# A change to a kernel

A Trainium2 kernel in Tile. Each change is traced through the code before it is run; then its result is given, and at the end why.

## The inputs

From the reference program:

~~~python
D_MODEL = 1024
BATCH = 1
SEQ = 512
DEPTH = 4
N_MIXERS = 3
N_HYENA = (DEPTH + 2) // 3
N_ATTN = (DEPTH + 1) // 3
N_POOL = DEPTH // 3
EPS = 1e-6
HY_ORDER = 2
HY_SHORT = 3
HY_EMB = 33
HY_BANDS = (HY_EMB - 1) // 2
HY_FW = 64
HY_INNER = 2
HY_TARGET = 1e-2
HY_FAST_PCT = 0.3
HY_SLOW_PCT = 1.5
HY_MIN_DECAY = math.log(HY_TARGET) / HY_SLOW_PCT
HY_MAX_DECAY = math.log(HY_TARGET) / HY_FAST_PCT
HEAD_DIM = 64
N_HEADS = D_MODEL // HEAD_DIM
N_KV = N_HEADS // 4
GROUP = N_HEADS // N_KV
WINDOW = 128
BLOCK = 128
REL_BUCKETS = 32
REL_MAX_DIST = 128
POOL_WINDOWS = (2, 4, 8, 16)
POOL_GROUP = D_MODEL // len(POOL_WINDOWS)
D_FF = -(-8 * D_MODEL // (3 * 256)) * 256
kernel_name = 'hybrid_hyena_swa_pool_encoder'
~~~

The reference program's inputs, by name, type and shape:

~~~text
x: float32 [1, 512, 1024]
norm_mix: float32 [4, 1024]
norm_ffn: float32 [4, 1024]
hy_w_in: float32 [2, 1024, 3072]
hy_b_in: float32 [2, 3072]
hy_conv_w: float32 [2, 3, 3072]
hy_conv_b: float32 [2, 3072]
hy_f_w1: float32 [2, 33, 64]
hy_f_b1: float32 [2, 64]
hy_f_wi: float32 [2, 2, 64, 64]
hy_f_bi: float32 [2, 2, 64]
hy_f_w3: float32 [2, 64, 4096]
hy_f_freq: float32 [2, 64]
hy_f_bias: float32 [2, 2, 1024]
hy_w_out: float32 [2, 1024, 1024]
hy_b_out: float32 [2, 1024]
at_w_qkv: float32 [1, 1024, 1536]
at_q_gain: float32 [1, 64]
at_k_gain: float32 [1, 64]
at_sink: float32 [1, 16]
at_w_o: float32 [1, 1024, 1024]
rel_table: float32 [32, 16]
pl_w: float32 [1, 4, 256, 256]
pl_b: float32 [1, 1024]
pl_scale: float32 [1, 1024]
ff_w_gate: float32 [4, 1024, 2816]
ff_w_up: float32 [4, 1024, 2816]
ff_w_down: float32 [4, 2816, 1024]
~~~

## The kernel

This version passes the check below. Parts that the changes do not touch are left out, as marked.

~~~python
import math
from contextlib import ExitStack
import numpy as np
import concourse.bass as bass
import concourse.tile as tile
from concourse import mybir
from concourse.masks import make_identity
F32 = mybir.dt.float32
F32R = mybir.dt.float32r
AF = mybir.ActivationFunctionType
ALU = mybir.AluOpType
AX = mybir.AxisListType
PSUM = bass.MemoryType.PSUM
DRAM = bass.MemoryType.DRAM
P = 128
D = 1024
KD = D // P
L = 512
R = 4
DEPTH = 4
FF = 2816
NF = FF // P
EPS = 1e-6
NB = L // P
NH = 16
HD = 64
NKV = 4
GS = 256
NG = D // GS
HY_EMB = 33
FW = 64
PW = P + 16
NEG = -1e30
WB = (2, 5)
UB = 8
WIDE = [[(1, 1)], [(1, 1)]]
FP = 6000
FA = 100
PI = math.pi
PI_DOWN = 3.1415925
MAGIC = 1.5 * 2.0 ** 23
TURN = (6.28125, 1.93500518798828125e-3, 3.0199159795074593e-07)
def pool_cols(n):
    return max(0, n * P - 8), min(L, n * P + P + 8)
def constants():
    f32 = np.float32
    c = {}
    f = np.arange(P)
    s = np.arange(P)
    fwd = np.zeros((P, 2, R, P))
    inv = np.zeros((P, R, 2, P))
    for r in range(R):
        n = ((2 * f[None, :] + 1) * (4 * s[:, None] + r)) % 2048
        a = n * (PI / 1024)
        fwd[:, 0, r] = np.cos(a)
        fwd[:, 1, r] = np.sin(a)
        inv[:, r, 0] = np.cos(a).T / 512
        inv[:, r, 1] = np.sin(a).T / 512
    c["dft_fwd"] = fwd.astype(f32)
    c["dft_inv"] = inv.astype(f32)
    c["dft_neg"] = np.stack([-fwd[:, 0, 2], -fwd[:, 1, 1], -fwd[:, 1, 2], -fwd[:, 0, 3]], 1).astype(f32)
    cc = np.arange(L)
    tpm = 4 * (cc % P) + cc // P
    bands = (HY_EMB - 1) // 2
    t = (np.arange(L, dtype=f32) / f32(L - 1)).astype(f32)
    ft = np.linspace(1e-4, bands - 1, bands).astype(f32)
    ang = (f32(2.0 * PI / L) * np.arange(L, dtype=f32))[:, None] * ft[None, :]
    z = np.concatenate([t[:, None], np.cos(ang), -np.sin(ang)], axis=1).astype(f32)
    c["zfeat"] = np.ascontiguousarray(z[tpm].T)
    d0, d1 = math.log(1e-2) / 1.5, math.log(1e-2) / 0.3
    deltas = np.abs(np.linspace(d0, d1, D).astype(f32))
    dec = np.exp((-t[:, None] * deltas[None, :]).astype(f32)).astype(f32)
    c["decay"] = np.ascontiguousarray(dec.reshape(P, R, D))
    rel = np.arange(4 * P) - (2 * P - 1)
    n = np.abs(rel)
    nf = np.maximum(n, 1).astype(f32)
    large = 8 + (np.log(nf / f32(8)) / f32(math.log(128 / 8)) * f32(8)).astype(np.int32)
    large = np.minimum(large, 15)
    buck = np.where(rel > 0, 16, 0) + np.where(n < 8, n, large)
    oh = np.zeros((33, 4 * P), f32)
    near = n <= P
    oh[buck[near], np.nonzero(near)[0]] = 1.0
    oh[32, ~near] = NEG
    c["bonehot"] = oh
    pb = np.zeros((P, 4, NB, PW))
    for g, w in enumerate((2, 4, 8, 16)):
        r = w // 2
        tt = np.arange(L)
        cnt = np.minimum(tt + r + 1, L) - np.maximum(tt - r, 0)
        m = (np.abs(tt[:, None] - tt[None, :]) <= r) / cnt[None, :] - np.eye(L)
        for n in range(NB):
            lo, hi = pool_cols(n)
            pb[:, g, n, :hi - lo] = m[n * P:(n + 1) * P, lo:hi]
    c["poolband"] = pb.astype(f32)
    return c
class Kernel:
    def __init__(self, ctx, tc, t, stages=None):
        self.ctx, self.tc, self.nc, self.t = ctx, tc, tc.nc, t
        self.n = 0
        self.stages = stages
        self.rn, self.kd, self.bias = {}, {}, {}
        self.pending = None
        self.hh, self.ready = {}, False
    def nm(self, s):
        self.n += 1
        return f"{s}_{self.n}"
    def tl(self, pool, shape, tag, dt=F32, bufs=None):
        kw = {} if bufs is None else {"bufs": bufs}
        return pool.tile(shape, dt, tag=tag, name=self.nm(tag), **kw)
    def setup(self):
        ctx, tc, nc = self.ctx, self.tc, self.nc
        self.per = per = ctx.enter_context(tc.tile_pool(name="per", bufs=1))
        self.wp = ctx.enter_context(tc.tile_pool(name="wp", bufs=2))
        self.wk = ctx.enter_context(tc.tile_pool(name="wk", bufs=2))
        self.mm = ctx.enter_context(tc.tile_pool(name="mm", bufs=4, space=PSUM))
        self.aux = ctx.enter_context(tc.tile_pool(name="aux", bufs=2, space=PSUM))
        self.dr = ctx.enter_context(tc.tile_pool(name="dr", bufs=1, space=DRAM))
        self.x = [self.tl(per, [P, L], f"x{k}") for k in range(KD)]
        self.ghs = self.tl(per, [P, KD, L], "ghs", F32R)
        self.gls = self.tl(per, [P, KD, L], "gls", F32R)
        self.gh = [self.ghs[:, k] for k in range(KD)]
        self.gl = [self.gls[:, k] for k in range(KD)]
        self.ident = self.tl(per, [P, P], "ident")
        with self.tc.high_priority(offset=10000):
            make_identity(nc, self.ident)
        self.ones = self.tl(per, [P, 1], "ones")
        nc.gpsimd.memset(self.ones, 1.0)
        self.mean1 = self.tl(per, [P, 1], "mean1")
        nc.gpsimd.memset(self.mean1, 1.0 / D)
    def load_x(self):
        nc, t = self.nc, self.t
        with self.tc.tile_pool(name="xin", bufs=1) as xp:
            with self.tc.high_priority(offset=20000):
                xs = [self.tl(xp, [P, R, L], f"xs{h}") for h in range(2)]
                for h in range(2):
                    nc.sync.dma_start(xs[h], t["x"][0].rearrange("(s r) d -> s r d", r=R)[:, :, h * L:(h + 1) * L])
                for k in range(KD):
                    ps = self.tl(self.mm, [P, L], "mm")
                    for r in range(R):
                        nc.tensor.transpose(ps[:, r * P:(r + 1) * P], xs[k // 4][:, r, k % 4 * P:(k % 4 + 1) * P],
                                            self.ident)
                    nc.scalar.copy(self.x[k], ps)
            self.load_vectors(xp)
    def load_vectors(self, xp):
        nc, t, per = self.nc, self.t, self.per
        def table(parts, name, eng=nc.sync):
            rows = sum(a.shape[0] for a in parts)
            stg = self.tl(xp, [P, P], f"s{name}")
            o = 0
            for a in parts:
                eng.dma_start(stg[o:o + a.shape[0]], a)
                o += a.shape[0]
            ps = self.tl(self.mm, [P, L], "mm")
            nc.tensor.transpose(ps[:, :rows], stg[:rows], self.ident[:rows, :rows])
            out = self.tl(per, [P, rows], name)
            nc.scalar.copy(out, ps[:, :rows])
            return out
        v = lambda a: a.rearrange("a (k p) -> (a k) p", p=P)
        with self.tc.high_priority(offset=15000):
# ... lines 160 to 162 left out
        self.g_mix = lambda i, k: va[:, 8 * i + k:8 * i + k + 1]
        self.g_ffn = lambda i, k: va[:, 32 + 8 * i + k:33 + 8 * i + k]
        self.pl_b = va[:, 64:72]
        self.pl_s = va[:, 72:80]
# ... lines 167 to 177 left out
        nc.scalar.mul(self.gq, self.gq, HD ** -0.5)
    def wload(self, w, k0, nk, c0, ncols):
        nc = self.nc
        with self.tc.high_priority(offset=10000):
            raw = self.tl(self.wp, [P, nk, ncols], "raw", bufs=WB[0])
            nc.sync.dma_start(raw, w[k0 * P:(k0 + nk) * P, c0:c0 + ncols].rearrange("(k p) c -> p k c", p=P))
            parts = []
            step = min(nk, 512 // ncols)
            for k in range(0, nk, step):
                hi = self.tl(self.wp, [P, step, ncols], "hi", F32R, bufs=WB[1])
                lo = self.tl(self.wp, [P, step, ncols], "lo", F32R, bufs=WB[1])
                nc.scalar.copy(hi, raw[:, k:k + step])
                nc.vector.tensor_tensor(lo, raw[:, k:k + step], hi.bitcast(F32), op=ALU.subtract)
                parts += [(hi[:, q], lo[:, q]) for q in range(step)]
        return parts
    def mm3(self, ps, ah, al, bh, bl, first, last):
        mm = self.nc.tensor.matmul
        mm(ps, ah, bh, start=first, stop=False)
        mm(ps, ah, bl, start=False, stop=False)
        mm(ps, al, bh, start=False, stop=last)
    def rstd_col(self, order, adder, room):
        nc = self.nc
        ssq = self.tl(self.wk, [P, L], "ssq", bufs=1)
        for k in range(KD):
            if k == 0:
                nc.scalar.activation(ssq, order(self.x[0]), AF.Square)
            else:
                sq = self.tl(self.wk, [P, L], "sq")
                nc.scalar.activation(sq, order(self.x[k]), AF.Square)
                adder.tensor_tensor(ssq, ssq, sq, op=ALU.add)
        ps = self.tl(room, [P, L], room.name)
        for r in range(R):
            nc.tensor.matmul(ps[:, r:r + 1], ssq[:, r * P:(r + 1) * P], self.mean1, start=True, stop=True)
        return self.rsqrt(ps[:, 0:R], [P, R], self.wk)
    def rsqrt(self, ps, shape, pool):
        nc = self.nc
        v, s, r, q = (self.tl(pool, shape, f"rs_{c}") for c in "vsrq")
        nc.vector.tensor_scalar(v, ps, EPS, None, op0=ALU.add)
        nc.scalar.activation(s, v, AF.Sqrt)
        nc.vector.reciprocal(r, s)
        nc.vector.tensor_tensor(q, r, r, op=ALU.mult)
        nc.vector.tensor_tensor(q, q, v, op=ALU.mult)
        nc.vector.tensor_scalar(q, q, -0.5, 1.5, op0=ALU.mult, op1=ALU.add)
        nc.vector.tensor_tensor(r, r, q, op=ALU.mult)
        return r
    @staticmethod
    def natural(a):
        return a.rearrange("p (r s) -> p s r", r=R)
    def rstd_row(self, adder):
        nc = self.nc
        rc = self.rstd_col(lambda a: a, adder, self.mm)
        ps = self.tl(self.mm, [P, L], "mm")
        for r in range(R):
            nc.tensor.matmul(ps[:, r * P:(r + 1) * P], rc[:, r:r + 1].broadcast_to([P, P]), self.ident,
                             start=True, stop=True)
        row = self.tl(self.wk, [P, L], "rstd", bufs=1)
        nc.scalar.copy(row, ps)
        return row
    def gx_split(self, g):
        nc = self.nc
        for k in range(KD):
            nc.scalar.activation(self.gh[k], self.x[k], AF.Copy, scale=g(k))
            nc.vector.scalar_tensor_tensor(self.gl[k], self.x[k], g(k), self.gh[k].bitcast(F32),
                                           op0=ALU.mult, op1=ALU.subtract)
    def ffn(self, i, last):
        nc, t = self.nc, self.t
        wg, wu, wd = t["ff_w_gate"][i], t["ff_w_up"][i], t["ff_w_down"][i]
        self.gx_split(lambda k: self.g_ffn(i, k))
        with self.tc.tile_pool(name=f"ffn{i}", bufs=2) as fp, self.tc.tile_pool(name=f"side{i}", bufs=1) as sp:
            side = self.early(sp)
            hh, hl = [], []
            for j in range(0, NF, 2):
                g = [self.tl(self.mm, [P, L], "mm") for _ in range(2)]
                u2 = self.tl(self.aux, [P, 2, L], "aux")
                u = [u2[:, 0], u2[:, 1]]
                for w, ps in ((wg, g), (wu, u)):
                    for k0 in (0, 4):
                        ws = self.wload(w, k0, 4, j * P, 2 * P)
                        for k in range(4):
                            for e in range(2):
                                c = slice(e * P, (e + 1) * P)
                                self.mm3(ps[e], ws[k][0][:, c], ws[k][1][:, c], self.gh[k0 + k], self.gl[k0 + k],
                                         k0 + k == 0, k0 + k == KD - 1)
                if j == 0:
                    rstd = self.rstd_row(nc.vector)
                else:
                    next(side, None)
                for e in range(2):
                    t1 = self.tl(fp, [P, L], "t1")
                    nc.vector.tensor_tensor(t1, g[e], rstd, op=ALU.mult)
                    nc.scalar.activation(t1, t1, AF.Silu)
                    t2 = self.tl(fp, [P, L], "t2")
                    nc.vector.tensor_tensor(t2, u[e], rstd, op=ALU.mult)
                    nc.vector.tensor_tensor(t2, t1, t2, op=ALU.mult)
                    a = self.tl(fp, [P, L], f"hh{j + e}", F32R, bufs=1)
                    b = self.tl(fp, [P, L], f"hl{j + e}", F32R, bufs=1)
                    nc.scalar.copy(a, t2)
                    nc.vector.tensor_tensor(b, t2, a.bitcast(F32), op=ALU.subtract)
                    hh.append(a)
                    hl.append(b)
            for half in range(2):
                if half == 0:
                    ps = [self.tl(self.mm, [P, L], "mm") for _ in range(4)]
                else:
                    p2 = [self.tl(self.aux, [P, 2, L], "aux") for _ in range(2)]
                    ps = [p2[0][:, 0], p2[0][:, 1], p2[1][:, 0], p2[1][:, 1]]
                for k0 in range(0, NF, 2):
                    ws = self.wload(wd, k0, 2, half * L, L)
                    for k in range(2):
                        for j in range(4):
                            c = slice(j * P, (j + 1) * P)
                            a, b = hh[k0 + k], hl[k0 + k]
                            st, sp = k0 + k == 0, k0 + k == NF - 1
                            if last:
                                self.mm3(ps[j], a[:, c], b[:, c], *ws[k], st, sp)
                            else:
                                self.mm3(ps[j], ws[k][0][:, c], ws[k][1][:, c], a, b, st, sp)
                if not last:
                    for j in range(4):
                        xk = self.x[4 * half + j]
                        nc.vector.tensor_tensor(xk, ps[j], xk, op=ALU.add)
                else:
                    self.store(fp, half, ps)
    def store(self, fp, half, ps):
        nc = self.nc
        ov = self.t["out"][0].rearrange("(s r) d -> s r d", r=R)
        for r in range(R):
            if half == 0:
                pt = self.tl(self.aux, [P, 2, L], "aux")[:, 0]
            else:
                pt = self.tl(self.mm, [P, L], "mm")
            for j in range(4):
# ... lines 310 to 315 left out
    def sine(self, fp, ps, b, fr, m):
        nc = self.nc
        a = self.tl(fp, [m, L], "sa")
        nc.vector.tensor_scalar(a, ps, b, fr, op0=ALU.add, op1=ALU.mult)
# ... lines 320 to 327 left out
        return h
    def filter_features(self, fp, hp, room, s):
        nc, t = self.nc, self.t
        zf = self.tl(fp, [HY_EMB, L], "zf")
# ... lines 332 to 354 left out
        lo = slice(FW, P)
# ... lines 356 to 360 left out
        c0 = o * D + q * GS
# ... lines 362 to 395 left out
    def filter_norm(self, fp, o, rn, ab, mx, fb):
        nc = self.nc
        n = GS // P
        pn = self.tl(self.aux, [P, 2, L], "aux")
        for k in range(n):
            nc.tensor.matmul(pn[:, 0, k:k + 1], mx[:, 0, k * P:(k + 1) * P], self.ones, start=True, stop=True)
        nc.vector.reciprocal(rn[:, o], pn[:, 0, 0:n])
        nc.tensor.matmul(pn[0:1, 1, :GS], self.ones, mx[:, 0], start=True, stop=True)
        t0 = self.tl(fp, [1, GS], "t0", bufs=1)
        nc.vector.tensor_tensor(t0, pn[0:1, 1, :GS], fb, op=ALU.mult)
        nc.vector.tensor_tensor(ab[0:1, 0, 0], ab[0:1, 0, 0], t0, op=ALU.add)
    def filter_spectrum(self, fp, s, o, q, ab, fwd, neg):
        nc = self.nc
        C, S = lambda r: fwd[:, 0, r], lambda r: fwd[:, 1, r]
# ... lines 410 to 413 left out
        for plan in (odd, even):
            ps = self.tl(self.aux, [P, 2, 2, GS], "aux")
            for ty in range(2):
                for e in range(2):
                    for m, (w, r) in enumerate(plan[ty][e]):
                        nc.tensor.matmul(ps[:, ty, e], w, ab[:, r, e], start=m == 0, stop=m == 1)
            parts.append(ps)
        ev = self.tl(fp, [P, 2, 2, GS], "k4", bufs=3)
        nc.scalar.copy(ev, parts[0])
        kd = self.dr.tile([P, 4, 2, GS], F32, tag=f"kd{s}{o}{q}", name=f"kd{s}{o}{q}")
        self.kd[s, o, q] = kd
        for h, op in ((0, ALU.add), (2, ALU.subtract)):
            kt = self.tl(fp, [P, 2, 2, GS], "k4", bufs=3)
            nc.vector.tensor_tensor(kt, parts[1], ev, op=op)
            nc.sync.dma_start(kd[:, h:h + 2], kt)
    def filters(self, s, fp, fwd, neg, ahead):
        nc, t = self.nc, self.t
        self.rn[s] = [self.tl(self.per, [P, 2, GS // P], f"rn{s}{q}") for q in range(NG)]
        units = [(o, q) for q in range(NG) for o in range(2)]
        dec = {}
        def times(o, q):
            if o == 0:
                dec[q] = self.tl(fp, [P, R, GS], "dec", bufs=1)
                nc.sync.dma_start(dec[q], t["decay"][:, :, q * GS:(q + 1) * GS])
            return self.filter_time(fp, s, o, q, self.hh[s], dec[q])
        with self.tc.high_priority(offset=ahead):
            nc.sync.dma_start(neg, t["dft_neg"])
            nc.sync.dma_start(fwd, t["dft_fwd"])
            made = times(*units[0])
        yield
        for n, (o, q) in enumerate(units):
            with self.tc.high_priority(offset=ahead):
                nxt = times(*units[n + 1]) if n + 1 < len(units) else None
                self.filter_norm(fp, o, self.rn[s][q], *made)
                self.filter_spectrum(fp, s, o, q, made[0], fwd, neg)
                made = nxt
            yield
    def hyena(self, s, i):
        nc, t = self.nc, self.t
        with self.tc.tile_pool(name=f"hy{s}", bufs=2) as hp, self.tc.tile_pool(name=f"hc{s}", bufs=1) as h1:
            self.fwd = self.tl(h1, [P, 2, R, P], "fwd")
            self.u = {}
            steps = None
            with ExitStack() as front:
                if s in self.rn:
                    nc.sync.dma_start(self.fwd, t["dft_fwd"])
                else:
                    fp = front.enter_context(self.tc.tile_pool(name=f"fil{s}", bufs=2))
                    f1 = front.enter_context(self.tc.tile_pool(name=f"mlp{s}", bufs=1))
                    with self.tc.high_priority(offset=FP + 10000):
                        for _ in self.filter_features(f1, fp, self.aux, s):
                            pass
                    neg = self.tl(fp, [P, 4, P], "neg", bufs=1)
                    steps = self.filters(s, fp, self.fwd, neg, FP)
                    next(steps)
                with self.tc.high_priority(offset=12000):
                    rstd = self.rstd_row(nc.vector)
                    for k in range(KD):
                        xn = self.tl(self.wk, [P, L], "sq")
                        nc.vector.scalar_tensor_tensor(xn, self.x[k], self.g_mix(i, k), rstd, op0=ALU.mult, op1=ALU.mult)
                        nc.scalar.copy(self.gh[k], xn)
                        nc.vector.tensor_tensor(self.gl[k], xn, self.gh[k].bitcast(F32), op=ALU.subtract)
                if steps:
                    for part, g in ((2, 0), (2, 1), (2, 2), (2, 3), (0, 0), (0, 1), (1, 0), (1, 1)):
                        self.u[part, g] = self.in_proj(hp, s, g, part)
                        next(steps)
            with self.tc.tile_pool(name=f"cv{s}", bufs=2) as cp, self.tc.tile_pool(name=f"z{s}", bufs=1) as zp:
                self.hyena_back(s, hp, cp, zp)
    def hyena_back(self, s, hp, cp, zp):
        nc, t, u = self.nc, self.t, self.u
        self.inv = self.tl(zp, [P, R, 2, P], "inv")
        nc.sync.dma_start(self.inv, t["dft_inv"])
        self.nf = self.tl(zp, [P, 2, 2, P], "nf")
        self.ni = self.tl(zp, [P, 4, P], "ni")
        nc.scalar.mul(self.nf, self.fwd[:, :, 2:4], -1.0)
        for j, (r, e) in enumerate(((1, 1), (2, 0), (2, 1), (3, 0))):
            nc.scalar.mul(self.ni[:, j], self.inv[:, r, e], -1.0)
        def project(part, half):
            for g in (2 * half, 2 * half + 1):
                if (part, g) not in u:
                    u[part, g] = self.in_proj(hp, s, g, part)
        def convolve(o, half):
            src, gate = ((2, 0), (0, 1))[o]
            with self.tc.high_priority(offset=5000):
                self.long_conv(cp, s, o, [(g, u[src, g], u[gate, g]) for g in (2 * half, 2 * half + 1)], (o, half) in WIDE[s])
        def back(half):
            zh = self.tl(zp, [P, 4, L], "zh", F32R)
            zl = self.tl(zp, [P, 4, L], "zl", F32R)
            with self.tc.high_priority(offset=5000):
                for g in range(2):
                    pt = self.tl(self.aux, [P, 2, L], "aux")
                    z = u[1, 2 * half + g]
                    for e in range(GS // P):
                        for r in range(R):
                            nc.tensor.transpose(pt[:, e, r * P:(r + 1) * P], z[:, r, e * P:(e + 1) * P], self.ident)
                    q = slice(2 * g, 2 * g + 2)
                    nc.scalar.copy(zh[:, q], pt)
                    nc.vector.tensor_tensor(zl[:, q], pt, zh[:, q].bitcast(F32), op=ALU.subtract)
            return zh, zl
        if u:
            self.flush()
            convolve(0, 0)
            project(0, 1)
            convolve(1, 0)
            z = back(0)
            self.flush()
            convolve(0, 1)
            project(1, 1)
            self.flush()
            self.out_proj(s, 0, *z)
            convolve(1, 1)
            self.out_proj(s, 1, *back(1))
        else:
            project(2, 0)
            project(0, 0)
            project(1, 0)
            convolve(0, 0)
            project(2, 1)
            convolve(1, 0)
            z = back(0)
            project(0, 1)
            self.flush()
            convolve(0, 1)
            project(1, 1)
            self.flush()
            self.out_proj(s, 0, *z)
            convolve(1, 1)
            self.out_proj(s, 1, *back(1))
    def in_proj(self, hp, s, g, part):
        nc, t = self.nc, self.t
        n = GS // P
        u = self.tl(hp, [P, R, GS], "u", bufs=UB)
        ps = [self.tl(self.mm, [P, L], "mm") for _ in range(n)]
        c0 = part * D + g * GS
        for k0 in (0, 4):
            ws = self.wload(t["hy_w_in"][s], k0, 4, c0, GS)
            for k in range(4):
                for e in range(n):
                    c = slice(e * P, (e + 1) * P)
                    self.mm3(ps[e], ws[k][0][:, c], ws[k][1][:, c], self.gh[k0 + k], self.gl[k0 + k],
                             k0 + k == 0, k0 + k == KD - 1)
        self.flush()
        j0 = c0 // P
        cw = self.hy_cw[s].rearrange("p (j c) -> p j c", j=3)[:, :, j0:j0 + n]
        cb = self.hy_cb(s, j0, j0 + n)
        if part < 2:
            rn = self.rn[s][g][:, part]
            cw0, cb0 = cw, cb
            cw = self.tl(hp, [P, 3, n], "cw")
            cb = self.tl(hp, [P, n], "cb")
            nc.vector.tensor_tensor(cw, cw0, rn.unsqueeze(1).broadcast_to([P, 3, n]), op=ALU.mult)
            nc.vector.tensor_tensor(cb, cb0, rn, op=ALU.mult)
        taps = []
        with self.tc.high_priority(offset=7000):
            for e in range(n):
                p = self.tl(hp, [P, L + 2 * P], "p")
                last = (R - 1) * P
                bias = self.hy_bi(s, j0 + e)
                nc.gpsimd.memset(p[:, 0:1], 0.0)
                nc.gpsimd.memset(p[:, L + 2 * P - 1:], 0.0)
                nc.scalar.activation(p[:, P:L + P], ps[e], AF.Identity, bias=bias)
                nc.scalar.activation(p[:, 1:P], ps[e][:, last:L - 1], AF.Identity, bias=bias)
                nc.scalar.activation(p[:, L + P:L + 2 * P - 1], ps[e][:, 1:P], AF.Identity, bias=bias)
                a = self.tl(hp, [P, L], "a")
                w = lambda q: cw[:, q, e:e + 1]
                nc.scalar.activation(a, p[:, P:L + P], AF.Identity, scale=w(1), bias=cb[:, e:e + 1])
                for q in (0, 2):
                    nc.vector.scalar_tensor_tensor(a, p[:, q * P:q * P + L], w(q), a, op0=ALU.mult, op1=ALU.add)
                taps.append(a)
        self.pending = u, taps
        return u
    def flush(self):
        if not self.pending:
            return
        u, taps = self.pending
        self.pending = None
        nc = self.nc
        with self.tc.high_priority(offset=7000):
            for e, a in enumerate(taps):
                pt = self.tl(self.mm, [P, R, P], "mm")
                for r in range(R):
                    nc.tensor.transpose(pt[:, r], a[:, r * P:(r + 1) * P], self.ident)
                nc.scalar.copy(u[:, :, e * P:(e + 1) * P], pt)
    def long_conv(self, hp, s, o, jobs, wide):
        nc = self.nc
        mm, tt = nc.tensor.matmul, nc.vector.tensor_tensor
        fwd, inv, nf, ni = self.fwd, self.inv, self.nf, self.ni
        chains = []
        for g, u, gate in jobs:
# ... lines 603 to 606 left out
            U = self.tl(hp, [P, 4, 2, GS], "c8")
# ... lines 608 to 633 left out
        for kt, a, b, U, gate in chains:
# ... lines 635 to 660 left out
            tt(gate, y, gate, op=ALU.mult)
    def out_proj(self, s, half, zh, zl):
        nc = self.nc
        for h in range(2):
# ... lines 665 to 677 left out
    def attention(self, i):
        nc, t = self.nc, self.t
        with self.tc.tile_pool(name="att1", bufs=1) as a1:
            self.v = self.tl(a1, [P, NB, NKV * HD], "v")
            self.qT = [self.tl(a1, [P, L], f"qT{j}") for j in range(NH // 2)]
            self.kT = [self.tl(a1, [P, L], f"kT{g}") for g in range(NKV)]
            fwd = self.tl(a1, [P, 2, R, P], "fwd")
            neg = self.tl(a1, [P, 4, P], "neg")
            units = [(g, n, e) for g in range(NKV) for n in range(NB) for e in range(2)]
            made, put = {}, {}
            with ExitStack() as inner:
                ap = inner.enter_context(self.tc.tile_pool(name="att", bufs=2))
                with self.tc.tile_pool(name="qkv", bufs=2) as qp, self.tc.tile_pool(name="mlp1", bufs=1) as m1:
                    for _ in self.early(m1):
                        pass
                    self.bias[0] = [self.load_bias(ap, 0, e) for e in range(2)]
                    for _ in self.qkv(i, qp, a1):
                        for j in range(2):
                            made[j] = self.scores(ap, *units[j])
                fp = inner.enter_context(self.tc.tile_pool(name="fil1", bufs=2))
                steps = self.filters(1, fp, fwd, neg, FA)
                next(steps)
                for j in range(len(units) + 3):
                    if 2 <= j < len(units):
                        made[j] = self.scores(ap, *units[j])
                    if 0 <= j - 2 < len(units):
                        put[j - 2] = self.mix_values(ap, *units[j - 2], *made.pop(j - 2))
                    if 0 <= j - 3:
                        self.put_values(*units[j - 3], put.pop(j - 3))
                    if 0 <= j - 1 < len(units):
                        made[j - 1] = self.turn(ap, *made[j - 1])
                    if j % 4 == 1:
                        next(steps, None)
            self.project(t["at_w_o"][0], self.natural)
    def qkv(self, i, ap, a1):
# ... lines 713 to 721 left out
        for cg in (2, 0, 1):
# ... lines 723 to 763 left out
            for j in range(4):
# ... lines 765 to 769 left out
                else:
                    nc.scalar.activation(kT[j], pt, AF.Copy, scale=self.gk)
    def early(self, pool):
        if not self.ready:
            self.ready = True
            yield from self.bias_rows(pool)
            yield from self.filter_features(pool, self.per, self.mm, 1)
    def bias_rows(self, pool):
# ... lines 778 to 783 left out
        ps = self.tl(self.mm, [P, L], "mm")
# ... lines 785 to 788 left out
        self.rows = self.dr.tile([NH, P, L], F32, tag="rows", name="rows")
# ... lines 790 to 792 left out
    def load_bias(self, ap, g, e):
        bias = self.tl(ap, [P, 2, 3 * P], "bias", bufs=3)
        h0 = 4 * g + 2 * e
        self.nc.gpsimd.dma_start(bias, bass.AP(self.rows.tensor, self.rows.offset + h0 * P * L + P - 1,
                                               [[L - 1, P], [P * L, 2], [1, 3 * P]]))
        return bias
    def scores(self, ap, g, n, e):
# ... lines 800 to 809 left out
        for j in range(2):
# ... lines 811 to 815 left out
            nc.vector.tensor_tensor_reduce(sj[:, :w], ps[:, :w], bias[:, j, b0:b0 + w],
                                           1.0, self.sink[:, h0 + j:h0 + j + 1], ALU.add, ALU.max, m[:, j:j + 1])
            s.append(sj)
        es = self.tl(ap, [P, 2], "es", bufs=4)
        nc.vector.tensor_tensor(es, self.sink[:, h0:h0 + 2], m[:, 0:2], op=ALU.subtract)
        nc.vector.tensor_scalar(m[:, 2:4], m[:, 0:2], -1.0, None, op0=ALU.mult)
        den = self.tl(ap, [P, 2], "den", bufs=4)
        for j in range(2):
            nc.scalar.activation(s[j][:, :w], s[j][:, :w], AF.Exp, bias=m[:, 2 + j:3 + j], accum_out=den[:, j:j + 1])
        nc.scalar.activation(es, es, AF.Exp)
        nc.vector.tensor_tensor(den, den, es, op=ALU.add)
        nc.vector.reciprocal(den, den)
        return kb, s, den
    def turn(self, ap, kb, s, den):
        nc = self.nc
        w = len(kb) * P
        pts, prs = [], []
        for j in range(2):
            pt = self.tl(self.mm, [P, L], "mm")
            for b in range(len(kb)):
                nc.tensor.transpose(pt[:, b * P:(b + 1) * P], s[j][:, b * P:(b + 1) * P], self.ident)
            pr = self.tl(ap, [P, 3 * P], "pr", bufs=4)
            if j:
                nc.scalar.copy(pr[:, :w], pt[:, :w])
            else:
                nc.vector.tensor_copy(pr[:, :w], pt[:, :w])
            pts.append(pt)
            prs.append(pr)
        return kb, pts, prs, den
    def mix_values(self, ap, g, n, e, kb, pts, prs, den):
        nc = self.nc
        o = self.tl(ap, [P, 2, HD], "o", bufs=3)
        for j in range(2):
            out = pts[j][:, 3 * P:3 * P + HD]
            for b, k in enumerate(kb):
                nc.tensor.matmul(out, prs[j][:, b * P:(b + 1) * P], self.v[:, k, g * HD:(g + 1) * HD],
                                 start=b == 0, stop=b == len(kb) - 1)
            nc.scalar.activation(o[:, j], out, AF.Copy, scale=den[:, j:j + 1])
        return o
    def put_values(self, g, n, e, o):
        nc = self.nc
        pt = self.tl(self.mm, [P, L], "mm")
        nc.tensor.transpose(pt[:, :P], o.rearrange("p j d -> p (j d)"), self.ident)
        hi = self.gh[2 * g + e][:, n * P:(n + 1) * P]
        nc.scalar.copy(hi, pt[:, :P])
        nc.vector.tensor_tensor(self.gl[2 * g + e][:, n * P:(n + 1) * P], pt[:, :P], hi.bitcast(F32), op=ALU.subtract)
    def project(self, w, order):
        nc = self.nc
        for j in range(0, KD, 2):
            ps = [self.tl(self.mm, [P, L], "mm") for _ in range(2)]
            for k0 in (0, 4):
                ws = self.wload(w, k0, 4, j * P, 2 * P)
                for k in range(4):
                    for e in range(2):
                        c = slice(e * P, (e + 1) * P)
                        self.mm3(ps[e], ws[k][0][:, c], ws[k][1][:, c], self.gh[k0 + k], self.gl[k0 + k],
                                 k0 + k == 0, k0 + k == KD - 1)
            for e in range(2):
                xk = order(self.x[j + e])
                nc.vector.tensor_tensor(xk, ps[e].rearrange("p (s r) -> p s r", r=R), xk, op=ALU.add)
    def pool(self):
        nc, t = self.nc, self.t
        with self.tc.tile_pool(name="pool", bufs=2) as pp:
            band = self.tl(pp, [P, 4, NB, PW], "band", bufs=1)
            nc.sync.dma_start(band, t["poolband"])
            nat = []
            for k in range(KD):
                xk = self.tl(pp, [P, L], f"nat{k}", bufs=1)
                nc.scalar.copy(xk, self.natural(self.x[k]))
                nat.append(xk)
            xt = []
            for n in range(NB):
                ps = self.tl(self.aux, [P, D], "aux")
                for k in range(KD):
                    nc.tensor.transpose(ps[:, k * P:(k + 1) * P], nat[k][:, n * P:(n + 1) * P], self.ident)
                sq = self.tl(pp, [P, D], "sq")
                ss = self.tl(pp, [P, 1], "ss")
                nc.scalar.activation(sq, ps, AF.Square, scale=1.0 / 32, accum_out=ss)
                rs = self.rsqrt(ss, [P, 1], pp)
                xn = self.tl(pp, [P, D], f"xn{n}", bufs=1)
                nc.vector.tensor_scalar(xn, ps, rs, None, op0=ALU.mult)
                xt.append(xn)
            bs = self.tl(pp, [P, KD], "bs", bufs=1)
            nc.vector.tensor_tensor(bs, self.pl_b, self.pl_s, op=ALU.mult)
            for k in range(KD):
                ps = self.tl(self.mm, [P, L], "mm")
                segs = []
                for n in range(NB):
                    lo, hi = pool_cols(n)
                    cuts = sorted({lo, max(lo, n * P + 8 * (n > 0)), min(hi, n * P + P - 8 * (n < NB - 1)), hi})
                    segs += [(c0, c1, n) for c0, c1 in zip(cuts, cuts[1:])]
                segs.sort()
                for q, (c0, c1, n) in enumerate(segs):
                    lo = pool_cols(n)[0]
                    nc.tensor.matmul(ps[:, c0:c1], xt[n][:, k * P:(k + 1) * P], band[:, k // 2, n, c0 - lo:c1 - lo],
                                     start=q == 0, stop=q == len(segs) - 1)
                d = self.tl(pp, [P, L], "d")
                nc.vector.tensor_scalar(self.natural(d), ps.rearrange("p (s r) -> p s r", r=R), self.g_mix(2, k), None,
                                        op0=ALU.mult)
                nc.scalar.copy(self.gh[k], d)
                nc.vector.tensor_tensor(self.gl[k], d, self.gh[k].bitcast(F32), op=ALU.subtract)
            for g in range(4):
                ws = self.wload(t["pl_w"][0, g], 0, 2, 0, 2 * P)
                for e in range(2):
                    j = 2 * g + e
                    c = slice(e * P, (e + 1) * P)
                    ps = self.tl(self.mm, [P, L], "mm")
                    for k in range(2):
                        self.mm3(ps, ws[k][0][:, c], ws[k][1][:, c], self.gh[2 * g + k], self.gl[2 * g + k], k == 0, k == 1)
                    y = self.tl(pp, [P, L], "y")
                    nc.scalar.activation(y, ps, AF.Identity, scale=self.pl_s[:, j:j + 1], bias=bs[:, j:j + 1])
                    nc.vector.tensor_tensor(self.x[j], self.x[j], y, op=ALU.add)
    def build(self):
        self.setup()
        self.load_x()
        for s in self.stages or [("mix", 0), ("ffn", 0), ("mix", 1), ("ffn", 1), ("mix", 2), ("ffn", 2), ("mix", 3), ("ffn", 3)]:
            if s[0] == "ffn":
                self.ffn(s[1], s[1] == DEPTH - 1)
            elif s[1] % 3 == 0:
                self.hyena(s[1] // 3, s[1])
            elif s[1] % 3 == 1:
                self.attention(s[1])
            else:
                self.pool()
_INS = ['x', 'norm_mix', 'norm_ffn', 'hy_w_in', 'hy_b_in', 'hy_conv_w', 'hy_conv_b', 'hy_f_w1', 'hy_f_b1',
        'hy_f_wi', 'hy_f_bi', 'hy_f_w3', 'hy_f_freq', 'hy_f_bias', 'hy_w_out', 'hy_b_out',
        'at_w_qkv', 'at_q_gain', 'at_k_gain', 'at_sink', 'at_w_o', 'rel_table',
        'pl_w', 'pl_b', 'pl_scale', 'ff_w_gate', 'ff_w_up', 'ff_w_down']
def kernel(**inputs):
    import concourse.bacc as _bacc
    from concourse.bass_utils import run_bass_kernel_spmd as _run
    nc = _bacc.Bacc("TRN2", target_bir_lowering=False, num_devices=1)
    arrays, t = {}, {}
    given = {name: np.ascontiguousarray(inputs[name]) for name in _INS}
    given.update(constants())
    for name, a in given.items():
        arrays[f"in_{name}"] = a
        t[name] = nc.dram_tensor(f"in_{name}", a.shape, F32, kind="ExternalInput").ap()
    t["out"] = nc.dram_tensor("out", (1, L, D), F32, kind="ExternalOutput").ap()
    with tile.TileContext(nc) as tc, ExitStack() as ctx:
        Kernel(ctx, tc, t).build()
    r = _run(nc, [arrays], core_ids=[0])
    return r.results[0]["out"]
~~~

## The check

Each version is built for the chip and then run in the instruction-level simulator with its race detector on. The run must end, and the outputs must be finite and agree with the reference within bounds. A version can fail by a data race, a semaphore race, a deadlock, NaN or inf, wrong values, a read of memory that it has not written, or a refusal by the build. The simulator fills memory that was never written with NaN and refuses most reads of bytes that still belong to an earlier tile. Tile gives a tile its slot at its first write; tiles of one tag take their slots in the order in which the code first writes them, while other ready work may be reordered; a deadlock over slots is found when the kernel is built.

## Change 1, to the kernel above

~~~diff
--- before.py
+++ after.py
@@ -29,19 +29,18 @@
 NG = D // GS
 HY_EMB = 33
 FW = 64
-PW = P + 16
 NEG = -1e30
 WB = (2, 5)
 UB = 8
 WIDE = [[(1, 1)], [(1, 1)]]
 FP = 6000
+AHEAD = 3000
+FRONT = [[(2, 0)], [(2, 1)], [], [(0, 0)], [(0, 1)], [(1, 0)], [], [(1, 1)]]
 FA = 100
 PI = math.pi
 PI_DOWN = 3.1415925
 MAGIC = 1.5 * 2.0 ** 23
 TURN = (6.28125, 1.93500518798828125e-3, 3.0199159795074593e-07)
-def pool_cols(n):
-    return max(0, n * P - 8), min(L, n * P + P + 8)
 def constants():
     f32 = np.float32
     c = {}
@@ -82,16 +81,18 @@
     oh[buck[near], np.nonzero(near)[0]] = 1.0
     oh[32, ~near] = NEG
     c["bonehot"] = oh
-    pb = np.zeros((P, 4, NB, PW))
+    pb, pe = np.zeros((P, 4, NB, P)), np.zeros((P, 4, 16))
     for g, w in enumerate((2, 4, 8, 16)):
         r = w // 2
         tt = np.arange(L)
         cnt = np.minimum(tt + r + 1, L) - np.maximum(tt - r, 0)
         m = (np.abs(tt[:, None] - tt[None, :]) <= r) / cnt[None, :] - np.eye(L)
         for n in range(NB):
-            lo, hi = pool_cols(n)
-            pb[:, g, n, :hi - lo] = m[n * P:(n + 1) * P, lo:hi]
+            pb[:, g, n] = m[n * P:(n + 1) * P, n * P:(n + 1) * P]
+        pe[:, g, :8] = m[0:P, P:P + 8]
+        pe[:, g, 8:] = m[P:2 * P, P - 8:P]
     c["poolband"] = pb.astype(f32)
+    c["pooledge"] = pe.astype(f32)
     return c
 class Kernel:
     def __init__(self, ctx, tc, t, stages=None):
@@ -244,7 +245,7 @@
         wg, wu, wd = t["ff_w_gate"][i], t["ff_w_up"][i], t["ff_w_down"][i]
         self.gx_split(lambda k: self.g_ffn(i, k))
         with self.tc.tile_pool(name=f"ffn{i}", bufs=2) as fp, self.tc.tile_pool(name=f"side{i}", bufs=1) as sp:
-            side = self.early(sp)
+            side = self.early(sp) if i == 0 else iter(())
             hh, hl = [], []
             for j in range(0, NF, 2):
                 g = [self.tl(self.mm, [P, L], "mm") for _ in range(2)]
@@ -474,8 +475,9 @@
                         nc.scalar.copy(self.gh[k], xn)
                         nc.vector.tensor_tensor(self.gl[k], xn, self.gh[k].bitcast(F32), op=ALU.subtract)
                 if steps:
-                    for part, g in ((2, 0), (2, 1), (2, 2), (2, 3), (0, 0), (0, 1), (1, 0), (1, 1)):
-                        self.u[part, g] = self.in_proj(hp, s, g, part)
+                    for some in FRONT:
+                        for part, g in some:
+                            self.u[part, g] = self.in_proj(hp, s, g, part)
                         next(steps)
             with self.tc.tile_pool(name=f"cv{s}", bufs=2) as cp, self.tc.tile_pool(name=f"z{s}", bufs=1) as zp:
                 self.hyena_back(s, hp, cp, zp)
@@ -513,10 +515,12 @@
         if u:
             self.flush()
             convolve(0, 0)
+            project(1, 0)
+            project(2, 1)
             project(0, 1)
+            self.flush()
             convolve(1, 0)
             z = back(0)
-            self.flush()
             convolve(0, 1)
             project(1, 1)
             self.flush()
@@ -873,47 +877,66 @@
             for e in range(2):
                 xk = order(self.x[j + e])
                 nc.vector.tensor_tensor(xk, ps[e].rearrange("p (s r) -> p s r", r=R), xk, op=ALU.add)
-    def pool(self):
-        nc, t = self.nc, self.t
-        with self.tc.tile_pool(name="pool", bufs=2) as pp:
-            band = self.tl(pp, [P, 4, NB, PW], "band", bufs=1)
+    def pool_turn(self, pool, half):
+        nc = self.nc
+        nat = []
+        for k in range(4 * half, 4 * half + 4):
+            xk = self.tl(pool, [P, L], f"nat{k}")
+            nc.scalar.copy(xk, self.natural(self.x[k]))
+            nat.append(xk)
+        out = []
+        for n in range(NB):
+            ps = self.tl(self.mm, [P, L], "mm")
+            for k in range(4):
+                nc.tensor.transpose(ps[:, k * P:(k + 1) * P], nat[k][:, n * P:(n + 1) * P], self.ident)
+            xt = self.tl(pool, [P, L], f"xt{half}{n}")
+            nc.vector.tensor_copy(xt, ps)
+            sq = self.tl(self.wk, [P, L], "sq")
+            nc.scalar.activation(sq, ps, AF.Square, scale=1.0 / 32, accum_out=self.pool_ss[:, half, n:n + 1])
+            out.append(xt)
+        return out
+    def pool(self, ahead):
+        nc, t = self.nc, self.t
+        self.pool_ss = self.tl(ahead, [P, 2, NB], "ss")
+        bs = self.tl(ahead, [P, KD], "bs")
+        nc.vector.tensor_tensor(bs, self.pl_b, self.pl_s, op=ALU.mult)
+        with self.tc.high_priority(offset=AHEAD):
+            xt = [self.pool_turn(ahead, 0)]
+        with self.tc.tile_pool(name="pool", bufs=2) as pp, self.tc.tile_pool(name="pool1", bufs=1) as p1:
+            band = self.tl(p1, [P, 4, NB, P], "band")
+            edge = self.tl(p1, [P, 4, 16], "edge")
+            near = [self.tl(p1, [P, 4, P], f"near{n}") for n in range(NB)]
+            far = [self.tl(p1, [P, 4, P], f"far{n}") for n in range(NB)]
             nc.sync.dma_start(band, t["poolband"])
-            nat = []
-            for k in range(KD):
-                xk = self.tl(pp, [P, L], f"nat{k}", bufs=1)
-                nc.scalar.copy(xk, self.natural(self.x[k]))
-                nat.append(xk)
-            xt = []
+            nc.sync.dma_start(edge, t["pooledge"])
             for n in range(NB):
-                ps = self.tl(self.aux, [P, D], "aux")
-                for k in range(KD):
-                    nc.tensor.transpose(ps[:, k * P:(k + 1) * P], nat[k][:, n * P:(n + 1) * P], self.ident)
-                sq = self.tl(pp, [P, D], "sq")
-                ss = self.tl(pp, [P, 1], "ss")
-                nc.scalar.activation(sq, ps, AF.Square, scale=1.0 / 32, accum_out=ss)
-                rs = self.rsqrt(ss, [P, 1], pp)
-                xn = self.tl(pp, [P, D], f"xn{n}", bufs=1)
-                nc.vector.tensor_scalar(xn, ps, rs, None, op0=ALU.mult)
-                xt.append(xn)
-            bs = self.tl(pp, [P, KD], "bs", bufs=1)
-            nc.vector.tensor_tensor(bs, self.pl_b, self.pl_s, op=ALU.mult)
+                nc.gpsimd.memset(far[n], 0.0)
+            xt.append(self.pool_turn(p1, 1))
+            ss = self.tl(p1, [P, NB], "st")
+            nc.vector.tensor_tensor(ss, self.pool_ss[:, 0], self.pool_ss[:, 1], op=ALU.add)
+            rs = self.rsqrt(ss, [P, NB], p1)
+            for n in range(NB):
+                f = rs[:, n:n + 1]
+                nc.vector.tensor_scalar(near[n], band[:, :, n], f, None, op0=ALU.mult)
+                nc.vector.tensor_scalar(far[n][96:P, :, 0:8], edge[96:P, :, 0:8], f[96:P], None, op0=ALU.mult)
+                nc.vector.tensor_scalar(far[n][0:32, :, P - 8:], edge[0:32, :, 8:], f[0:32], None, op0=ALU.mult)
             for k in range(KD):
                 ps = self.tl(self.mm, [P, L], "mm")
-                segs = []
+                c, g = slice(k % 4 * P, (k % 4 + 1) * P), k // 2
+                x = xt[k // 4]
                 for n in range(NB):
-                    lo, hi = pool_cols(n)
-                    cuts = sorted({lo, max(lo, n * P + 8 * (n > 0)), min(hi, n * P + P - 8 * (n < NB - 1)), hi})
-                    segs += [(c0, c1, n) for c0, c1 in zip(cuts, cuts[1:])]
-                segs.sort()
-                for q, (c0, c1, n) in enumerate(segs):
-                    lo = pool_cols(n)[0]
-                    nc.tensor.matmul(ps[:, c0:c1], xt[n][:, k * P:(k + 1) * P], band[:, k // 2, n, c0 - lo:c1 - lo],
-                                     start=q == 0, stop=q == len(segs) - 1)
-                d = self.tl(pp, [P, L], "d")
-                nc.vector.tensor_scalar(self.natural(d), ps.rearrange("p (s r) -> p s r", r=R), self.g_mix(2, k), None,
-                                        op0=ALU.mult)
-                nc.scalar.copy(self.gh[k], d)
-                nc.vector.tensor_tensor(self.gl[k], d, self.gh[k].bitcast(F32), op=ALU.subtract)
+                    terms = [(x[n][:, c], near[n][:, g])]
+                    if n:
+                        terms.append((x[n - 1][96:P, c], far[n - 1][96:P, g]))
+                    if n < NB - 1:
+                        terms.append((x[n + 1][0:32, c], far[n + 1][0:32, g]))
+                    for q, (w, v) in enumerate(terms):
+                        nc.tensor.matmul(ps[:, n * P:(n + 1) * P], w, v, start=q == 0, stop=q == len(terms) - 1)
+                src = ps.rearrange("p (s r) -> p s r", r=R)
+                gain = self.g_mix(2, k)
+                nc.scalar.activation(self.natural(self.gh[k]), src, AF.Copy, scale=gain)
+                nc.vector.scalar_tensor_tensor(self.natural(self.gl[k]), src, gain, self.natural(self.gh[k].bitcast(F32)),
+                                               op0=ALU.mult, op1=ALU.subtract)
             for g in range(4):
                 ws = self.wload(t["pl_w"][0, g], 0, 2, 0, 2 * P)
                 for e in range(2):
@@ -928,15 +951,20 @@
     def build(self):
         self.setup()
         self.load_x()
-        for s in self.stages or [("mix", 0), ("ffn", 0), ("mix", 1), ("ffn", 1), ("mix", 2), ("ffn", 2), ("mix", 3), ("ffn", 3)]:
-            if s[0] == "ffn":
-                self.ffn(s[1], s[1] == DEPTH - 1)
-            elif s[1] % 3 == 0:
-                self.hyena(s[1] // 3, s[1])
-            elif s[1] % 3 == 1:
-                self.attention(s[1])
-            else:
-                self.pool()
+        todo = self.stages or [(kind, i) for i in range(DEPTH) for kind in ("mix", "ffn")]
+        with ExitStack() as ahead:
+            for n, (kind, i) in enumerate(todo):
+                if kind == "ffn":
+                    if todo[n + 1:n + 2] == [("mix", 2)]:
+                        self.ahead = ahead.enter_context(self.tc.tile_pool(name="ahead", bufs=1))
+                    self.ffn(i, i == DEPTH - 1)
+                elif i % 3 == 0:
+                    self.hyena(i // 3, i)
+                elif i % 3 == 1:
+                    self.attention(i)
+                else:
+                    self.pool(self.ahead)
+                    ahead.close()
 _INS = ['x', 'norm_mix', 'norm_ffn', 'hy_w_in', 'hy_b_in', 'hy_conv_w', 'hy_conv_b', 'hy_f_w1', 'hy_f_b1',
         'hy_f_wi', 'hy_f_bi', 'hy_f_w3', 'hy_f_freq', 'hy_f_bias', 'hy_w_out', 'hy_b_out',
         'at_w_qkv', 'at_q_gain', 'at_k_gain', 'at_sink', 'at_w_o', 'rel_table',
~~~

### Trace

1. The hunks, in order.
- Constants: `PW` and `pool_cols` go; `AHEAD`, `FRONT` come.
- `constants`: `poolband` becomes [128,4,4,128] diagonal blocks; new `pooledge` [128,4,16].
- `ffn`: `early` only for i == 0.
- `hyena`: `FRONT` drives `in_proj` and `next(steps)`; tag "u" (UB = 8), `self.rn`.
- `hyena_back`, `if u:` branch: `project(1,0)`, `project(2,1)` added, one `flush` moved.
- `pool_turn`, `pool`: tags nat, xt, near, far, edge; "mm" PSUM tiles; matmuls with 32-partition operands.
- `build`: pool "ahead" opened before ffn 1, closed after `pool`.

2. `early`. `self.ready` is set at the first `next(side, None)` in ffn 0, so later calls yielded nothing. `iter(())` gives the same stream.

3. `FRONT` against `filters`. `filters` yields 1 + 8 times; one `next` before the loop, eight in it (eight entries). Units run (0,0),(1,0),(0,1),(1,1),(0,2),...; after entry t, unit t is normed. Does a projection read `rn[s][g][:, part]` before `filter_norm` writes it?
- (0,0) at entry 3 needs unit 0; units 0–2 done.
- (0,1) at entry 4 needs unit 2; done.
- (1,0) at entry 5 needs unit 1; (1,1) at entry 7 needs unit 3; both done.
- Part 2 skips `rn` through `if part < 2`.
Each read follows its write.

4. Flushes and "u" slots in layer 0. The front makes six tiles: (2,0),(2,1),(0,0),(0,1),(1,0),(1,1). The first `flush` writes (1,1). `convolve(0,0)` reads src 2, gate 0 for g = 0,1. `project(1,0)` finds both present. `project(2,1)` makes tiles 7 and 8. `project(0,1)` makes (0,2), (0,3), tiles 9 and 10, first written in flushes traced after `convolve(0,0)`, which holds the last reads of (2,0), (2,1); those slots free. The explicit `flush` writes (0,3) before `convolve(0,1)`. `project(1,1)` makes tiles 11 and 12, after `convolve(1,0)` has finished with (0,0), (0,1). Every wait points backwards in trace order. The body of `long_conv` is partly left out.

5. Pool "ahead". Opened at n = 3 (ffn 1), closed after `pool` exits its own pools: stack order holds. Size per partition: nat0–3 8 KiB, xt00–03 8 KiB, ss and bs small, about 16 KiB beside ffn 1. Ffn peak: per about 50 KiB (x 16, ghs/gls 32, tables), wp 8 + 10 + 10 = 28, wk about 8.5, ffn 88 + 8 = 96; about 183, plus 16 is about 199 KiB against about 208 usable. In ffn 1 "side" is empty. The tables are left out, the margin is some 9 KiB.

6. `pool_turn`. Transposes write four [128,128] blocks of one bank. Then `nc.vector.tensor_copy(xt, ps)` and `nc.scalar.activation(sq, ps, ...)` read the same bank from two engines. The Trainium skill, "PSUM — Partial Sum Buffer", counts read against read as a collision; both reads are within one tile, where Tile's bank tracker serialises pairs of different engines. `pool_ss[:, half, n]` is written for half 0 and 1, n = 0..3, before `ss` adds them. Scale 1/32 squared is 1/1024: the sum of both halves is the mean square over D. `self.x` is read after ffn 1's adds, ordered by tile history.

7. `near` and `far`. `far[n]` is memset whole, then rows 96..127, columns 0..7 get m[0:P, P:P+8] times rs, and rows 0..31, columns 120..127 get m[P:2P, P-8:P] times rs. Radius is at most 8, so source rows 120..127 and 0..7 lie inside those ranges. Counts at tokens 120..135 are interior (w+1), as at the 256 and 384 boundaries, so one edge table serves all. Each scalar `f[96:P]`, `f[0:32]` starts on the partition of its input. The normaliser moves from x to the band by source token: same product.

8. Band matmuls, k = 0, all into one bank `ps`.
- n = 0, columns 0..127: term 0 K = 128 with start; term 1 `x[1][0:32]`, `far[1][0:32]`, row tile 0.
- n = 1, columns 128..255: term 0 full with start; term 1 `x[0][96:128]`, `far[0][96:128]`, row tile 96; term 2 `x[2][0:32]`, `far[2][0:32]`, row tile 0.
- n = 2: as n = 1.
- n = 3: full, then row tile 96.
Written-bits: each start clears the bank's bits, but the earlier groups are complete and keep their data; the start sets bits on its own 128 columns, and the later terms add. Arithmetic is right, operands of each matmul start on the same partition.

9. Do two row tiles write one bank together? At n = 1, terms 1 and 2 are consecutive TensorE instructions, tile rows 96..127 and rows 0..31, both with M = 128, both writing `ps[:, 128:256]`: same bank, same quadrants, same bytes. The Trainium skill, "TensorE: Matmul & The Clock Gate", says matmuls in distinct row groups run concurrently, starting a few ns apart; start and end order holds, but the writes overlap. The PSUM page named in step 6 says different row tiles may not use one bank at once, leaves the synchronisation to software, and records error 1004 for such pairs. Tile gives two TensorE instructions queue order only, which does not cover row tiles. No line in the loop puts a wait or another tile between terms 1 and 2. The old segments all used K = 128, so this pair is new. It occurs for n = 1 and n = 2 of every k: sixteen unordered pairs.

10. Evacuation. `self.natural(self.gh[k])` is a [128, s, r] view matching `src` in natural order; ScalarE writes gh, VectorE takes one PSUM input, a pointer scalar and gh. Both read `ps` within one tile, tracked. `g = k // 2` matches 256-wide groups. The remaining projection is unchanged.

11. Weighing. Steps 2–8 and 10 close; space is a possible build refusal but counts below the limit. The start at partition 96 is among the allowed tile positions. Step 9 stands on every schedule: the row-96 and row-0 matmuls into one bank at n = 1, k = 0 of the pooling layer have nothing between them. The forecast is a PSUM bank conflict reported as a data race, with a build refusal of that pattern or of space as the lesser alternative.

Verdict before the run: it fails with a data race (chance of passing: 17 in 100).

### Result

The version failed with a data race.

~~~text
PsumBankConflict: PSUM bank conflict (core 0): PE WRITE(mm_2417_11271) and the earlier PE WRITE(mm_2417_11271) both use PSUM bank 1, partitions 0-31, and nothing orders them: the earlier instruction is PE instruction #5706 and engine PE is only synchronized with PE instructions through #5703. PSUM collision: two Tensor Engine matmuls from different row tiles (stationary operands at SBUF partitions 0 and 96, tiling mode 32x128) write the same PSUM bank quadrant (partitions 0-127 and 0-127) without ordering. The PE array runs different row tiles of one tiling mode concurrently; on trn2 this is NRT error 1004 (PSUM_COLLISION) at 4 or more fp32 columns per matmul and silently wrong sums at 1-2 columns.
Prior Instruction I-11273 :  PE Matmult wait:S[DVE_49]>=1525 out=[dt.float32@mm_2417_11271_set:[[512, 128], [1, 128]]] in=[dt.float32@far1_2393_11193_set:[[512, 32], [1, 128]], dt.float32@xt01_2378_11158_set:[[512, 32], [1, 128]]] start_tensor_calc=False stop_tensor_calc=True tile_size=(32, 128) tile_position=(0, 0) 
Current Instruction I-11275 :  PE Matmult out=[dt.float32@mm_2417_11271_set+128:[[512, 128], [1, 128]]] in=[dt.float32@far0_2392_11192_set+49152:[[512, 32], [1, 128]], dt.float32@xt00_2375_11149_set+49152:[[512, 32], [1, 128]]] start_tensor_calc=False stop_tensor_calc=False tile_size=(32, 128) tile_position=(96, 0) 
~~~

## Trying a fix

Step 9 found this fault. The message's pair crosses its groups: I-11273 is n = 0's far1 term, tile (0, 0); I-11275 is n = 1's far0 term, tile (96, 0). Synchronisation through #5703 misses #5706. All edge terms need K = 128, with columns separating far's two corners.

~~~diff
--- before.py
+++ after.py
@@ -926,11 +926,12 @@
                 x = xt[k // 4]
                 for n in range(NB):
-                    terms = [(x[n][:, c], near[n][:, g])]
+                    terms = [(0, P, x[n][:, c], near[n])]
                     if n:
-                        terms.append((x[n - 1][96:P, c], far[n - 1][96:P, g]))
+                        terms.append((0, 8, x[n - 1][:, c], far[n - 1]))
                     if n < NB - 1:
-                        terms.append((x[n + 1][0:32, c], far[n + 1][0:32, g]))
-                    for q, (w, v) in enumerate(terms):
-                        nc.tensor.matmul(ps[:, n * P:(n + 1) * P], w, v, start=q == 0, stop=q == len(terms) - 1)
+                        terms.append((P - 8, P, x[n + 1][:, c], far[n + 1]))
+                    for q, (a, b, w, v) in enumerate(terms):
+                        nc.tensor.matmul(ps[:, n * P + a:n * P + b], w, v[:, g, a:b], start=n + q == 0,
+                                         stop=n == NB - 1 and q == len(terms) - 1)
                 src = ps.rearrange("p (s r) -> p s r", r=R)
                 gain = self.g_mix(2, k)
~~~

Every band matmul now spans all 128 rows, so no two row tiles meet. The memset zeros the other rows of each eight-column corner, so the extra rows add nothing. One start per bank clears the written-bits; each block's full term overwrites, then its edges add, as in the old segment loop. No tile is added. Values beyond this point are the remaining risk, mainly the pooling sums, and their indices recount correctly. Chance of passing: 88 in 100.

The patched version passed the check.

The run confirms that the band sums pass with eight-column edges and no reported bank conflict; it was not run on a chip. The patch cures the fault and gives up the 32-row edge matmuls. "All edge terms need K = 128" is too strong: by the rule, separate banks for the row tiles, with their sums added afterwards, would also serve; this was not run. The old segment loop shares with the patch the single start, but it cut its segments eight columns to either side of the block boundaries and had no full term per block. The changed `start` and `stop` flags were not tested alone, so nothing shows that they were needed.

## Why change 1 failed

The rule, from the message and the Trainium skill, "PSUM — Partial Sum Buffer": different row tiles of one tiling mode must not write one bank quadrant unordered, and the unit is the bank quadrant, not the columns. In the reported pair the two writes fall in different columns, and the full-height start term of n = 1 is issued between them without ordering them for the check. Before the change, the segment loop used only 128-row matmuls.

On a chip, the adjacent row-96 and row-0 pair at n = 1 fits the message's error 1004 at 128 columns (not run); whether the reported pair overlaps there is not settled.

The trace in hindsight. Step 9 decided it, with the right rule. It missed the pair reported. Incomplete in step 9: "sixteen unordered pairs" counts only the adjacent pairs inside blocks n = 1 and n = 2; the bank-level rule also catches row 0 closing block n against row 96 of block n + 1. Per k the row tiles run 0, 96, 0, 96, 0, 96: five successive pairs, forty over eight k. Step 11 is true of the pair it names at n = 1, k = 0, but the conflict reported comes earlier and spans n = 0 to n = 1. The pass of the patched version, which adds no tile, clears the doubt over space. That version has no 32-row band matmul, so it says nothing on a refusal of that pattern; change 1 itself clears that doubt, since a version is built before the run that reported the race. Step 4 rested on the left-out `long_conv`, step 5 on guessed table sizes.

To carry over. When a change slices matmul operands to fewer than 128 partitions at different starts, list all such matmuls that write one PSUM bank quadrant, across accumulation groups and disjoint columns. Any two of one tiling mode on different row tiles must not write one bank quadrant unordered; a full-height matmul between them did not satisfy the check here.
